# A change to a kernel

A Trainium2 kernel in Tile. Each change is traced through the code before it is run; then its result is given, and at the end why.

## The inputs

From the reference program:

~~~python
D_MODEL = 1024
BATCH = 1
SEQ = 512
DEPTH = 2
HEAD_DIM_ATTN = 64
N_HEADS_SB = 8
N_HEADS_DIL = 8
WIDTH_SB = N_HEADS_SB * HEAD_DIM_ATTN
WIDTH_DIL = N_HEADS_DIL * HEAD_DIM_ATTN
ATTN_WIDTH = WIDTH_SB + WIDTH_DIL
DIL_CONFIGS = ((128, 1), (512, 4), (2048, 16))
Q_BLOCK = 128
NUM_BUCKETS = 32
MAX_DISTANCE = 2048
N_HEADS_MLSTM = 8
HEAD_DIM_MLSTM = D_MODEL // N_HEADS_MLSTM
MLSTM_WIDTH = N_HEADS_MLSTM * HEAD_DIM_MLSTM
MLSTM_CHUNK = 128
CONV_WIDTH = 4
FORGET_BIAS_LO = 3.0
FORGET_BIAS_HI = 6.0
D_FF = 2816
N_EVEN = (DEPTH + 1) // 2
N_ODD = DEPTH // 2
EPS = 1e-6
kernel_name = 'hybrid_stickbreak_dilated_mlstm_macaron'
_drawn_inputs = setup_inputs
def setup_inputs(seed: int = 0) -> dict:
    key = jax.random.key(seed)
    ks = jax.random.split(key, 16)
    nrm = jax.random.normal
    x = nrm(ks[0], (BATCH, SEQ, D_MODEL), jnp.float32)
    norm_g = 1.0 + 0.02 * nrm(ks[1], (DEPTH, 6, D_MODEL), jnp.float32)
    ffn_w_gate = nrm(ks[2], (DEPTH, 2, D_MODEL, D_FF), jnp.float32) * D_MODEL ** -0.5
    ffn_w_up = nrm(ks[3], (DEPTH, 2, D_MODEL, D_FF), jnp.float32) * D_MODEL ** -0.5
    ffn_w_down = nrm(ks[4], (DEPTH, 2, D_FF, D_MODEL), jnp.float32) * D_FF ** -0.5
    attn_w_in = nrm(ks[5], (N_EVEN, D_MODEL, 3 * ATTN_WIDTH), jnp.float32) * D_MODEL ** -0.5
    attn_w_out = nrm(ks[6], (N_EVEN, ATTN_WIDTH, D_MODEL), jnp.float32) * ATTN_WIDTH ** -0.5
    rel_bias = 0.5 * nrm(ks[7], (NUM_BUCKETS, N_HEADS_DIL), jnp.float32)
    mlstm_w_in = nrm(ks[8], (N_ODD, D_MODEL, 4 * MLSTM_WIDTH + 2 * N_HEADS_MLSTM), jnp.float32) * D_MODEL ** -0.5
    b_i = 0.1 * nrm(ks[9], (N_ODD, N_HEADS_MLSTM), jnp.float32)
    b_f = (jnp.linspace(FORGET_BIAS_LO, FORGET_BIAS_HI, N_HEADS_MLSTM, dtype=jnp.float32)[None]
           + 0.1 * nrm(ks[10], (N_ODD, N_HEADS_MLSTM), jnp.float32))
    mlstm_b_gates = jnp.concatenate([b_i, b_f], axis=-1)
    mlstm_conv_w = nrm(ks[11], (N_ODD, CONV_WIDTH, 2 * MLSTM_WIDTH), jnp.float32) * CONV_WIDTH ** -0.5
    mlstm_head_g = 1.0 + 0.02 * nrm(ks[12], (N_ODD, MLSTM_WIDTH), jnp.float32)
    mlstm_w_out = nrm(ks[13], (N_ODD, MLSTM_WIDTH, D_MODEL), jnp.float32) * MLSTM_WIDTH ** -0.5
    return {'x': x, 'norm_g': norm_g, 'ffn_w_gate': ffn_w_gate, 'ffn_w_up': ffn_w_up,
            'ffn_w_down': ffn_w_down, 'attn_w_in': attn_w_in, 'attn_w_out': attn_w_out,
            'rel_bias': rel_bias, 'mlstm_w_in': mlstm_w_in, 'mlstm_b_gates': mlstm_b_gates,
            'mlstm_conv_w': mlstm_conv_w, 'mlstm_head_g': mlstm_head_g, 'mlstm_w_out': mlstm_w_out}
def setup_inputs(seed=0):
    import zlib
    import numpy as np
    out = dict(_drawn_inputs(seed))
    spreads = {}
    factors = {}
    for name, (base, spread) in spreads.items():
        noise = np.random.default_rng([zlib.crc32(name.encode()), seed]).standard_normal(out[name].shape)
        drawn = base * np.exp(spread * noise) if base else spread * noise
        out[name] = jnp.asarray(drawn.astype(out[name].dtype))
    for name, factor in factors.items():
        out[name] = (out[name] * factor).astype(out[name].dtype)
    return out
~~~

## The kernel

This version passes the check below.

~~~python
import math
from contextlib import ExitStack
import numpy as np
import concourse.bass as bass
import concourse.tile as tile
from concourse import mybir
from concourse.masks import make_identity
F32 = mybir.dt.float32
F32R = mybir.dt.float32r
AF = mybir.ActivationFunctionType
ALU = mybir.AluOpType
PSUM = bass.MemoryType.PSUM
P = 128
T = 512
D = 1024
KT = 8
TB = 4
NF = 22
EPS = 1e-6
NEG = -1e30
BLK = {0: (0, 0, 0), 1: (1, 0, 512), 3: (1, 384, 896), 2: (2, 0, 1024)}
BANKS = ((0, 512), (512, 512), (1024, 256))
GROUPS = (4, 4, 4, 5, 5)
class Trunk:
    def __init__(self, ctx, tc, a):
        self.ctx, self.tc, self.nc, self.a = ctx, tc, tc.nc, a
        nc = tc.nc
        self.cp = ctx.enter_context(tc.tile_pool(name="cp", bufs=1))
        self.pp = ctx.enter_context(tc.tile_pool(name="pp", bufs=1))
        self.ps = ctx.enter_context(tc.tile_pool(name="ps", bufs=8, space=PSUM))
        self.ident = self.cp.tile([P, P], F32, name="ident")
        make_identity(nc, self.ident)
        self.mhalf = self.cp.tile([P, 1], F32, name="mhalf")
        nc.gpsimd.memset(self.mhalf, -0.5)
        self.x = self.pp.tile([P, TB, D], F32, name="x")
        self.y = self.pp.tile([P, TB, D], F32, name="y")
        self.xnh = self.pp.tile([P, KT, T], F32R, name="xnh")
        self.xnl = self.pp.tile([P, KT, T], F32R, name="xnl")
        self.clk, self.tasks, self.seq, self.busy = 0.0, [], 0, False
        self.xn_done = set()
    def mm(self, out, lhsT, rhs, start, stop, f32=False):
        self.nc.tensor.matmul(out, lhsT=lhsT, rhs=rhs, start=start, stop=stop, skip_group_check=True)
        n = 1
        for d in rhs.shape[1:]:
            n *= d
        self.clk += 4 * n * 0.417 if f32 else max(n, 256) * 0.417
    def spawn(self, gen, delay=0.0):
        self.seq += 1
        self.tasks.append((self.clk + delay, self.seq, gen))
    def step(self):
        self.tasks.sort(key=lambda t: t[:2])
        _, q, gen = self.tasks.pop(0)
        self.busy = True
        d = next(gen, None)
        self.busy = False
        if d is not None:
            self.tasks.append((self.clk + d, q, gen))
    def tick(self):
        if not self.busy:
            while self.tasks and min(t[0] for t in self.tasks) <= self.clk:
                self.step()
    def require(self, cond):
        while not cond():
            self.clk = max(self.clk, min(t[0] for t in self.tasks))
            self.step()
    def bank(self, name):
        return self.ps.tile([P, 512], F32, tag="ps", name=name)
    def chunk(self, src, n=1024, ring=None, tag="w", bufs=None):
        nc = self.nc
        raw = self.pp.tile([P, 1024], F32, tag="raw", bufs=3, name="raw")
        nc.sync.dma_start(raw[:, :n], src)
        pool = ring or self.ring
        hi = pool.tile([P, 1024], F32R, tag=tag + "hi", bufs=bufs or self.ring_bufs, name="whi")
        lo = pool.tile([P, 1024], F32R, tag=tag + "lo", bufs=bufs or self.ring_bufs, name="wlo")
        nc.scalar.copy(hi[:, :n], raw[:, :n])
        nc.vector.tensor_sub(lo[:, :n], raw[:, :n], hi[:, :n])
        return hi, lo
    def mm3(self, out, lhs, rhs, start, stop):
        self.mm(out, lhs[0], rhs[0], start, False)
        self.mm(out, lhs[0], rhs[1], False, False)
        self.mm(out, lhs[1], rhs[0], False, stop)
        self.tick()
    def proj(self, out, w, t0=0, t1=T, m=P, kstep=P):
        for k in range(KT):
            ws = [c[:, k * kstep:k * kstep + m] for c in w]
            xs = [c[:, k, t0:t1] for c in (self.xnh, self.xnl)]
            self.mm3(out[:m, t0:t1], ws, xs, k == 0, k == KT - 1)
    def split(self, hi, lo, src):
        self.nc.scalar.copy(hi, src)
        self.nc.vector.tensor_sub(lo, src, hi)
    def gain(self, l, i):
        g = self.pp.tile([P, D], F32, tag="gb", bufs=2, name="gb")
        self.nc.sync.dma_start(g, self.a["norm_g"][l * 6 + i:l * 6 + i + 1, :].partition_broadcast(P))
        return g
    def rstd(self, src, half):
        nc = self.nc
        ss = self.pp.tile([P, 1], F32, tag="ss", bufs=4, name="ss")
        junk = self.pp.tile([P, D], mybir.dt.bfloat16, tag="junk", bufs=1, name="junk")
        nc.scalar.activation(junk, src, AF.Square, accum_out=ss)
        f = 4.0 if half else 1.0
        v = self.pp.tile([P, 1], F32, tag="v", bufs=4, name="v")
        nc.vector.tensor_scalar(v, ss, f / D, f * EPS, op0=ALU.mult, op1=ALU.add)
        r = self.pp.tile([P, 1], F32, tag="r", bufs=4, name="r")
        nc.gpsimd.tensor_tensor(r, v, self.mhalf, op=ALU.pow)
        return r
    def pre(self, tb, g):
        nc = self.nc
        xt = self.x[:, tb, :]
        r = self.rstd(xt, False)
        xs = self.pp.tile([P, D], F32, tag="xs", bufs=1, name="xs")
        nc.vector.scalar_tensor_tensor(xs, xt, r, g, op0=ALU.mult, op1=ALU.mult)
        yield self.pre_wait
        for h in range(2):
            pt = self.bank("pt")
            for j in range(4):
                k = 4 * h + j
                nc.tensor.transpose(pt[:, j * P:(j + 1) * P], xs[:, k * P:(k + 1) * P], self.ident)
                self.clk += 109
            pv = pt.rearrange("p (k t) -> p k t", k=4)
            self.split(self.xnh[:, 4 * h:4 * h + 4, tb * P:(tb + 1) * P],
                       self.xnl[:, 4 * h:4 * h + 4, tb * P:(tb + 1) * P], pv)
        yield 2200
        self.xn_done.add(tb)
    def half(self, h):
        self.require(lambda: {2 * h, 2 * h + 1} <= self.xn_done)
    def post(self, tb, g, half):
        nc = self.nc
        yt, xt = self.y[:, tb, :], self.x[:, tb, :]
        r = self.rstd(yt, half)
        nc.vector.scalar_tensor_tensor(yt, yt, r, g, op0=ALU.mult, op1=ALU.mult)
        nc.gpsimd.tensor_add(xt, xt, yt)
    def down(self, hs, ws, first, then=None):
        nc = self.nc
        n = len(hs)
        for tb in range(TB):
            po = [self.bank("po") for _ in range(2)]
            for i in range(n):
                st = [c[:, tb * P:(tb + 1) * P] for c in hs[i]]
                for (a, b) in ((0, 0), (0, 1), (1, 0)):
                    for h in range(2):
                        self.mm(po[h], st[a], ws[i][b][:, h * 512:(h + 1) * 512],
                                i == 0 and a == b, i == n - 1 and a == 1)
                    self.tick()
            for h in range(2):
                dst = self.y[:, tb, h * 512:(h + 1) * 512]
                if first:
                    nc.scalar.copy(dst, po[h])
                else:
                    nc.vector.tensor_add(dst, dst, po[h])
            if then:
                then(tb)
    def ffn(self, l, w, then):
        nc, a = self.nc, self.a
        with self.tc.tile_pool(name=f"ffn{l}{w}", bufs=1, reuse_waits="tile") as fp:
            self.ring, self.ring_bufs = fp, 6
            f0 = 0
            for gi, G in enumerate(GROUPS):
                fs = list(range(f0, f0 + G))
                f0 += G
                hs = []
                banks, ws = {}, {}
                nab = 3 if gi == 0 else 0
                if nab:
                    self.half(0)
                for f in fs[:nab]:
                    ws[f] = (self.chunk(a["gate"][l, w, f]), self.chunk(a["up"][l, w, f]))
                    banks[f] = (self.bank("pg"), self.bank("pu"))
                    for b, c in zip(banks[f], ws[f]):
                        self.proj(b, c, 0, 256)
                if nab:
                    self.half(1)
                    self.xn_done.clear()
                for f in fs[:nab]:
                    for b, c in zip(banks[f], ws[f]):
                        self.proj(b, c, 256, 512)
                    hs.append(self.glu(fp, *banks[f]))
                for f in fs[nab:]:
                    pg, pu = self.bank("pg"), self.bank("pu")
                    self.proj(pg, self.chunk(a["gate"][l, w, f]))
                    self.proj(pu, self.chunk(a["up"][l, w, f]))
                    hs.append(self.glu(fp, pg, pu))
                ds = [self.chunk(a["down"][l, w, f], tag="d", bufs=5) for f in fs]
                self.down(hs, ds, gi == 0, then if gi == len(GROUPS) - 1 else None)
    def glu(self, fp, pg, pu):
        nc = self.nc
        s = fp.tile([P, T], F32, tag="s", bufs=2, name="s")
        nc.scalar.activation(s, pg, AF.Silu)
        h = fp.tile([P, T], F32, tag="h", bufs=2, name="h")
        nc.vector.tensor_mul(h, s, pu)
        hi = fp.tile([P, T], F32R, tag="hhi", bufs=5, name="hhi")
        lo = fp.tile([P, T], F32R, tag="hlo", bufs=5, name="hlo")
        self.split(hi, lo, h)
        return hi, lo
    def attention(self, then):
        nc, a = self.nc, self.a
        with self.tc.tile_pool(name="att", bufs=1, reuse_waits="tile") as ap, \
                self.tc.tile_pool(name="dram", bufs=1, space=bass.MemoryType.DRAM) as dp:
            self.ap = ap
            self.ring, self.ring_bufs, self.p5 = ap, 4, 2
            tri = ap.tile([P, 2, P], F32R, name="tri")
            trif = ap.tile([P, 2, P], F32, tag="f5", bufs=2, name="trif")
            nc.sync.dma_start(trif, a["tri"])
            nc.vector.tensor_copy(tri, trif)
            self.tri = tri
            self.flip = ap.tile([P, P], F32, name="flip")
            nc.sync.dma_start(self.flip, a["flip"])
            self.toeplitz_rows(dp)
            mix = {}
            sb = lambda i: (i, 4 + i)
            dl = lambda i: (12 + i, 16 + i)
            qk = {}
            t01 = [self.chunk(a["attn_in"][i]) for i in (*sb(0), *sb(1))]
            b01 = [self.bank("pq") for _ in t01]
            for t0 in (0, 256):
                self.half(t0 // 256)
                for b, c in zip(b01, t01):
                    self.proj(b, c, t0, t0 + 256)
            self.xn_done.clear()
            qk[0] = self.qk_split(*b01[:2])
            qk[1] = self.qk_split(*b01[2:])
            vs = {0: self.values(a["attn_v"], 0)}
            for i in range(8):
                nxt = i + 1 if i else None
                if i == 2 or i == 4 or i == 6:
                    vs[i // 2] = self.values(a["attn_v"], i // 2)
                qb, kb = qk.pop(i)
                mh = ap.tile([P, T], F32R, tag="mhi", bufs=4, name="mhi")
                ml = ap.tile([P, T], F32R, tag="mlo", bufs=4, name="mlo")
                mix[i] = (mh, ml)
                for r in range(2):
                    v = [c[:, :, (i % 2) * P:(i % 2) * P + P] for c in vs[i // 2]]
                    if i < 4:
                        pv = self.stick(qb, kb, v, r * 64)
                    else:
                        pv = self.dilated(qb, kb, v, r * 64, 2 * (i - 4) + r)
                    sl = slice(r * 64, r * 64 + 64)
                    self.split(mh[sl, :], ml[sl, :], pv[sl, :])
                if i + 2 < 8:
                    j = i + 2
                    ts = sb(j) if j < 4 else dl(j - 4)
                    bs = []
                    for t in ts:
                        b = self.bank("pq")
                        self.proj(b, self.chunk(a["attn_in"][t]))
                        bs.append(b)
                    qk[j] = self.qk_split(*bs)
                if i == 5:
                    ws = [self.chunk(a["attn_out"][k]) for k in range(4)]
                    self.down([mix[k] for k in range(4)], ws, True)
            ws = [self.chunk(a["attn_out"][k]) for k in range(4, 8)]
            self.down([mix[k] for k in range(4, 8)], ws, False, then)
    def qk_split(self, pq, pk):
        nc, ap = self.nc, self.ap
        out = []
        for n, b, sc in (("q", pq, 0.125), ("k", pk, 1.0)):
            hi = ap.tile([P, T], F32R, tag=n + "hi", bufs=2, name=n + "hi")
            lo = ap.tile([P, T], F32R, tag=n + "lo", bufs=2, name=n + "lo")
            nc.scalar.activation(hi, b, AF.Copy, scale=sc)
            nc.vector.scalar_tensor_tensor(lo, b, sc, hi, op0=ALU.mult, op1=ALU.subtract)
            out.append((hi, lo))
        return out
    def values(self, src, n):
        ap = self.ap
        bs = [self.bank("pv") for _ in range(2)]
        for c in range(2):
            w = self.chunk(src[n, c])
            for kk in range(4):
                k = 4 * c + kk
                rhs = [q[:, kk * 256:kk * 256 + 256] for q in w]
                for tb in range(TB):
                    lhs = [q[:, k, tb * P:(tb + 1) * P] for q in (self.xnh, self.xnl)]
                    o = bs[tb // 2][:, (tb % 2) * 256:(tb % 2) * 256 + 256]
                    self.mm3(o, lhs, rhs, k == 0 and tb % 2 == 0, k == KT - 1)
        hi = ap.tile([P, TB, 256], F32R, tag="vhi", bufs=2, name="vhi")
        lo = ap.tile([P, TB, 256], F32R, tag="vlo", bufs=2, name="vlo")
        for n in range(2):
            self.split(hi[:, 2 * n:2 * n + 2, :], lo[:, 2 * n:2 * n + 2, :],
                       bs[n].rearrange("p (t c) -> p t c", t=2))
        return hi, lo
    def scores_t(self, qb, kb, r, k=64):
        bs = [self.bank("z") for _ in range(3)]
        for jb, (b, c, _) in BLK.items():
            n = T - jb * P
            self.mm3(bs[b][:, c:c + n], [t[r:r + k, jb * P:(jb + 1) * P] for t in kb],
                     [t[r:r + k, jb * P:] for t in qb], jb != 3, True)
        return bs
    def attend(self, hi, lo, v):
        pv = self.bank("pv")
        for jb, (_, _, f) in BLK.items():
            n = T - jb * P
            self.mm3(pv[:, jb * P:], [c[:, jb, :] for c in v], [c[:, f:f + n] for c in (hi, lo)],
                     jb == 0, jb == 2)
        return pv
    def f5(self, name):
        return self.ap.tile([P, 1280], F32, tag="f5", bufs=2, name=name)
    def r5(self):
        return [self.ap.tile([P, 1280], F32R, tag=t, bufs=self.p5, name=t) for t in ("p5hi", "p5lo")]
    def causal(self, t, strict, fill=0.0):
        b = -1 if strict else 0
        d3 = t[:, :1280].rearrange("p (a c) -> p a c", c=P)
        for blk, n in ((d3[:, 0:9:4, :], 3), (d3[:, 7:8, :], 1)):
            self.nc.gpsimd.affine_select(out=blk, in_=blk, pattern=[[0, n], [1, P]], compare_op=ALU.is_ge,
                                         fill=fill, base=b, channel_multiplier=-1)
    def stick(self, qb, kb, v, r):
        nc = self.nc
        z = self.scores_t(qb, kb, r)
        e = self.f5("e")
        for (f, n), b in zip(BANKS, z):
            nc.scalar.activation(e[:, f:f + n], b[:, :n], AF.Abs)
        nc.scalar.activation(e, e, AF.Exp, scale=-1.0)
        nc.scalar.activation(e, e, AF.Ln, bias=1.0)
        sp = self.f5("sp")
        for (f, n), b in zip(BANKS, z):
            nc.vector.scalar_tensor_tensor(sp[:, f:f + n], b[:, :n], 0.0, e[:, f:f + n],
                                           op0=ALU.max, op1=ALU.add)
        self.causal(sp, True)
        hi, lo = self.r5()
        self.split(hi, lo, sp)
        for jb, (b, c, f) in BLK.items():
            n = T - jb * P
            for j in range(jb, TB):
                nn, ff = T - j * P, BLK[j][2]
                o = z[b][:, c + (j - jb) * P:c + n]
                for s in (hi, lo):
                    nc.tensor.matmul(o, lhsT=self.tri[:, int(j > jb), :], rhs=s[:, ff:ff + nn],
                                     start=False, stop=(j == TB - 1 and s is lo), skip_group_check=True)
        w = self.f5("w")
        for (f, n), b in zip(BANKS, z):
            nc.scalar.activation(w[:, f:f + n], b[:, :n], AF.Exp)
        self.causal(w, True)
        hi, lo = self.r5()
        self.split(hi, lo, w)
        return self.attend(hi, lo, v)
    def toeplitz_rows(self, dp):
        nc, a, ap = self.nc, self.a, self.ap
        rb = ap.tile([32, 8], F32, name="rb")
        nc.sync.dma_start(rb, a["rel_bias"])
        oh = ap.tile([32, 640], F32, tag="f5", bufs=2, name="oh")
        nc.sync.dma_start(oh, a["onehot"])
        lm = ap.tile([8, 640], F32, tag="f5", bufs=2, name="lm")
        nc.sync.dma_start(lm, a["lnm"])
        for h in range(2):
            b = self.bank("tz")
            nc.tensor.matmul(b[:8, :320], lhsT=rb, rhs=oh[:, h * 320:h * 320 + 320], start=True, stop=True)
            nc.vector.tensor_add(lm[:, h * 320:h * 320 + 320], lm[:, h * 320:h * 320 + 320], b[:8, :320])
        self.tz = dp.tile([8, 640], F32, name="tz")
        nc.sync.dma_start(self.tz, lm)
    def dilated(self, qb, kb, v, r, h):
        nc, ap = self.nc, self.ap
        tzr = ap.tile([P, T], F32, tag="tzr", bufs=1, name="tzr")
        src = self.tz[h:h + 1, 0:T]
        nc.sync.dma_start(tzr, bass.AP(src.tensor, src.offset, [[1, P], [1, T]]))
        tb = self.bank("tb")
        nc.tensor.matmul(tb, lhsT=self.flip, rhs=tzr, start=True, stop=True)
        tz = ap.tile([P, T], F32, tag="tz", bufs=1, name="tzt")
        nc.scalar.copy(tz, tb)
        bs = [self.bank("z") for _ in range(3)]
        lay = {3: (0, 0, 0), 2: (1, 0, 512), 0: (1, 384, 896), 1: (2, 0, 1024)}
        s = self.f5("s")
        mx = ap.tile([P, 4], F32, tag="mx", bufs=2, name="mx")
        ls = ap.tile([P, 4], F32, tag="ls", bufs=2, name="ls")
        for i, (b, c, f) in lay.items():
            n = (i + 1) * P
            self.mm3(bs[b][:, c:c + n], [t[r:r + 64, i * P:(i + 1) * P] for t in qb],
                     [t[r:r + 64, :n] for t in kb], i != 0, True)
        for i, (b, c, f) in lay.items():
            n = (i + 1) * P
            nc.vector.tensor_tensor_reduce(s[:, f:f + n], bs[b][:, c:c + n], tz[:, 384 - i * P:], 1.0, -3e38,
                                           op0=ALU.add, op1=ALU.max, accum_out=mx[:, i:i + 1])
        nc.vector.tensor_scalar(mx, mx, -1.0, None, op0=ALU.mult)
        for i, (b, c, f) in lay.items():
            n = (i + 1) * P
            nc.scalar.activation(s[:, f:f + n], s[:, f:f + n], AF.Exp, bias=mx[:, i:i + 1],
                                 accum_out=ls[:, i:i + 1])
        nc.vector.reciprocal(ls, ls)
        for i, (b, c, f) in lay.items():
            n = (i + 1) * P
            nc.vector.tensor_scalar(s[:, f:f + n], s[:, f:f + n], ls[:, i:i + 1], None, op0=ALU.mult)
        pt = [self.bank("pt") for _ in range(3)]
        for jb, (b, c, _) in BLK.items():
            for i in range(jb, TB):
                f = lay[i][2]
                nc.tensor.transpose(pt[b][:, c + (i - jb) * P:c + (i - jb + 1) * P],
                                    s[:, f + jb * P:f + (jb + 1) * P], self.ident)
        hi, lo = self.r5()
        for (f, n), b in zip(BANKS, pt):
            self.split(hi[:, f:f + n], lo[:, f:f + n], b[:, :n])
        return self.attend(hi, lo, v)
    def mlstm(self, then):
        nc, a = self.nc, self.a
        with self.tc.tile_pool(name="mls", bufs=1, reuse_waits="tile") as ap, \
                self.tc.tile_pool(name="dramm", bufs=1, space=bass.MemoryType.DRAM) as dp:
            self.ap = ap
            self.ring, self.ring_bufs, self.p5 = ap, 4, 1
            self.cw = ap.tile([P, 16, 4], F32, name="cw")
            nc.sync.dma_start(self.cw, a["conv_w"])
            hg = ap.tile([P, KT], F32, name="hg")
            nc.sync.dma_start(hg, a["head_g"])
            onf = ap.tile([P, P], F32, name="onf")
            nc.gpsimd.memset(onf, 1.0 / P)
            ones = ap.tile([P, P], F32R, name="ones")
            nc.vector.tensor_scalar(ones, onf, float(P), None, op0=ALU.mult)
            srcs = [(a["mlstm_in"][0], P, 1024), (a["mlstm_in"][8], P, 1024), (a["gates"], 64, 512)]
            cs = [self.chunk(s, n) for s, _, n in srcs]
            bs = [self.bank("pq") for _ in cs]
            for t0 in (0, 256):
                self.half(t0 // 256)
                for b, c, (_, m, _) in zip(bs, cs, srcs):
                    self.proj(b, c, t0, t0 + 256, m, m)
            self.xn_done.clear()
            qk = {0: (self.conv(bs[0], 0), self.conv(bs[1], 8))}
            rows, ucol = self.gate_rows(bs[2], dp)
            vs = {0: self.values(a["mlstm_v"], 0)}
            mix = {}
            def qkp(h):
                r = []
                for t in (h, 8 + h):
                    b = self.bank("pq")
                    self.proj(b, self.chunk(a["mlstm_in"][t]))
                    r.append(self.conv(b, t))
                qk[h] = r
            qkp(1)
            for h in range(8):
                if h % 2 == 0 and h:
                    vs[h // 2] = self.values(a["mlstm_v"], h // 2)
                v = [c[:, :, (h % 2) * P:(h % 2) * P + P] for c in vs[h // 2]]
                qb, kb = qk.pop(h)
                bt = ap.tile([P, 1792], F32, tag="bt", bufs=2, name="bt")
                nc.sync.dma_start(bt, rows[h:h + 1, :].partition_broadcast(P))
                self.causal(bt, False, NEG)
                for jb, (_, _, f) in BLK.items():
                    n = T - jb * P
                    nc.scalar.activation(bt[:, f:f + n], bt[:, f:f + n], AF.Exp, bias=ucol[:, jb, h:h + 1])
                z = self.scores_t(qb, kb, 0, P)
                for (f, n), b in zip(BANKS, z):
                    nc.vector.tensor_mul(bt[:, f:f + n], bt[:, f:f + n], b[:, :n])
                hi, lo = self.r5()
                self.split(hi, lo, bt[:, :1280])
                hb = self.attend(hi, lo, v)
                nb = self.bank("nb")
                for jb, (_, _, f) in BLK.items():
                    n = T - jb * P
                    for s in (hi, lo):
                        nc.tensor.matmul(nb[:, jb * P:], lhsT=ones, rhs=s[:, f:f + n],
                                         start=(jb == 0 and s is hi), stop=(jb == 2 and s is lo),
                                         skip_group_check=True)
                ob = self.bank("ob")
                self.proj(ob, self.chunk(a["mlstm_in"][24 + h]))
                eo = ap.tile([P, T], F32, tag="eo", bufs=1, name="eo")
                nc.scalar.activation(eo, ob, AF.Exp, scale=-1.0)
                nc.gpsimd.tensor_scalar(eo, eo, 1e38, None, op0=ALU.min)
                nc.scalar.activation(eo, eo, AF.Ln, bias=1.0)
                sq = ap.tile([P, T], F32, tag="sq", bufs=1, name="sq")
                nc.scalar.activation(sq, hb, AF.Square)
                sb = self.bank("sb")
                nc.tensor.matmul(sb, lhsT=onf, rhs=sq, start=True, stop=True)
                n2 = ap.tile([P, T], F32, tag="n2", bufs=1, name="n2")
                nc.scalar.activation(n2, nb, AF.Square)
                nc.vector.scalar_tensor_tensor(n2, n2, EPS, bt[:, 1280:], op0=ALU.mult, op1=ALU.max)
                nc.vector.tensor_add(n2, n2, sb)
                nc.scalar.activation(n2, n2, AF.Ln)
                nc.vector.scalar_tensor_tensor(n2, n2, -0.5, eo, op0=ALU.mult, op1=ALU.subtract)
                nc.scalar.activation(n2, n2, AF.Exp)
                nc.vector.scalar_tensor_tensor(n2, hb, hg[:, h:h + 1], n2, op0=ALU.mult, op1=ALU.mult)
                mh = ap.tile([P, T], F32R, tag="mhi", bufs=4, name="mhi")
                ml = ap.tile([P, T], F32R, tag="mlo", bufs=4, name="mlo")
                self.split(mh, ml, n2)
                mix[h] = (mh, ml)
                if h + 2 < 8:
                    qkp(h + 2)
                if h == 3:
                    ws = [self.chunk(a["mlstm_out"][k]) for k in range(4)]
                    self.down([mix[k] for k in range(4)], ws, True)
            ws = [self.chunk(a["mlstm_out"][k]) for k in range(4, 8)]
            self.down([mix[k] for k in range(4, 8)], ws, False, then)
    def conv(self, b, t):
        nc, ap, cw = self.nc, self.ap, self.cw
        n = "q" if t < 8 else "k"
        c = ap.tile([P, T], F32, tag="cv", bufs=2, name="cv")
        nc.scalar.activation(c, b, AF.Copy, scale=cw[:, t, 3:4])
        for s in (1, 2, 3):
            nc.vector.scalar_tensor_tensor(c[:, s:], b[:, :T - s], cw[:, t, 3 - s:4 - s], c[:, s:],
                                           op0=ALU.mult, op1=ALU.add)
        nc.scalar.activation(c, c, AF.Silu)
        sc = P ** -0.5 if t < 8 else 1.0
        hi = ap.tile([P, T], F32R, tag=n + "hi", bufs=2, name=n + "hi")
        lo = ap.tile([P, T], F32R, tag=n + "lo", bufs=2, name=n + "lo")
        nc.scalar.activation(hi, c, AF.Copy, scale=sc)
        nc.vector.scalar_tensor_tensor(lo, c, sc, hi, op0=ALU.mult, op1=ALU.subtract)
        return hi, lo
    def gate_rows(self, gb, dp):
        nc, a, ap = self.nc, self.a, self.ap
        bg = ap.tile([64, 1], F32, name="bg")
        nc.sync.dma_start(bg, a["b_gates"])
        st = ap.tile([8, 2, T], F32, tag="bt", bufs=2, name="st")
        nc.sync.dma_start(st, a["starts"])
        row = lambda n: ap.tile([64, T], F32, tag=n, bufs=2 if n == "cv" else 1, name=n + "_r")
        f, e, u, m = row("sq"), row("n2"), row("eo"), row("cv")
        bt = ap.tile([P, 1792], F32, tag="bt", bufs=2, name="bt")
        R = bt[:8, :]
        nc.vector.tensor_scalar(f[32:40], gb[32:40, :], bg[32:40], None, op0=ALU.add)
        nc.scalar.activation(e[32:40], f[32:40], AF.Abs)
        nc.scalar.activation(e[32:40], e[32:40], AF.Exp, scale=-1.0)
        nc.scalar.activation(e[32:40], e[32:40], AF.Ln, bias=1.0)
        lf = e[0:8]
        nc.vector.scalar_tensor_tensor(lf, f[32:40], 0.0, e[32:40], op0=ALU.min, op1=ALU.subtract)
        b = f[0:8]
        nc.vector.tensor_tensor_scan(b, st[:, 0, :], lf, 0.0, op0=ALU.mult, op1=ALU.add)
        ur = u[0:8]
        nc.vector.scalar_tensor_tensor(ur, gb[0:8, :], bg[0:8], b, op0=ALU.add, op1=ALU.subtract)
        mr = m[0:8]
        nc.vector.tensor_tensor_scan(mr, st[:, 1, :], ur, NEG, op0=ALU.add, op1=ALU.max)
        mp = ap.tile([8, 4], F32, name="mp")
        nc.vector.memset(mp, 0.0)
        gs = ap.tile([8, 4, 4], F32, name="gs")
        nc.vector.memset(gs, 0.0)
        end = lambda t, c: t[:, c * P + P - 1:c * P + P]
        for c in range(3):
            nc.vector.tensor_scalar(mp[:, c + 1:c + 2], mp[:, c:c + 1], end(mr, c), end(b, c),
                                    op0=ALU.max, op1=ALU.add)
            nc.vector.tensor_scalar(gs[:, :c + 1, c + 1], gs[:, :c + 1, c], end(b, c), None, op0=ALU.add)
        for c in range(4):
            sl = slice(c * P, c * P + P)
            nc.vector.tensor_scalar(mr[:, sl], mr[:, sl], mp[:, c:c + 1], None, op0=ALU.max)
            for jb in range(c + 1):
                o = BLK[jb][2] + (c - jb) * P
                nc.vector.tensor_scalar(R[:, o:o + P], mr[:, sl], -1.0, gs[:, jb, c:c + 1],
                                        op0=ALU.mult, op1=ALU.add)
        nc.vector.tensor_add(b, b, mr)
        nc.scalar.activation(b, b, AF.Exp, scale=-1.0)
        nc.vector.tensor_scalar(b, b, 1e18, None, op0=ALU.min)
        nc.vector.scalar_tensor_tensor(R[:, 1280:], b, EPS, b, op0=ALU.mult, op1=ALU.mult)
        rows = dp.tile([8, 1792], F32, name="rows")
        nc.sync.dma_start(rows, R)
        ut = self.bank("ut")
        for c in range(4):
            nc.tensor.transpose(ut[:, c * 8:c * 8 + 8], ur[:, c * P:c * P + P], self.ident[:8, :8])
        ucol = ap.tile([P, 4, 8], F32, name="ucol")
        nc.scalar.copy(ucol, ut[:, :32].rearrange("p (c h) -> p c h", c=4))
        return rows, ucol
def build(tc, a, phases=("f00", "att", "f01", "f10", "mls", "f11")):
    with ExitStack() as ctx:
        k = Trunk(ctx, tc, a)
        nc = tc.nc
        xin = a["x"].rearrange("(b p) d -> p b d", p=P)
        xout = a["out"].rearrange("(b p) d -> p b d", p=P)
        for tb in range(TB):
            nc.sync.dma_start(k.x[:, tb, :], xin[:, tb, :])
        order = [("f00", 0, 0, 1), ("att", 0, 2, 3), ("f01", 0, 4, 5),
                 ("f10", 1, 0, 1), ("mls", 1, 2, 3), ("f11", 1, 4, 5)]
        order = [o for o in order if o[0] in phases]
        g = k.gain(order[0][1], order[0][2])
        k.pre_wait = 3500
        for tb in range(TB):
            k.spawn(k.pre(tb, g))
            k.tick()
        for n, (ph, l, gi, go) in enumerate(order):
            last = n == len(order) - 1
            gpost = k.gain(l, go)
            gnext = None if last else k.gain(order[n + 1][1], order[n + 1][2])
            half = ph[0] == "f"
            def then(tb):
                k.post(tb, gpost, half)
                if last:
                    nc.sync.dma_start(xout[:, tb, :], k.x[:, tb, :])
                else:
                    k.pre_wait = 10500
                    k.spawn(k.pre(tb, gnext))
                    k.tick()
            if ph[0] == "f":
                k.ffn(l, int(ph[2]), then)
            elif ph == "att":
                k.attention(then)
            else:
                k.mlstm(then)
def pack(i):
    c = np.ascontiguousarray
    tiles = lambda w: c(w.reshape(w.shape[:-2] + (KT, P, -1, P)).swapaxes(-4, -2).reshape(w.shape[:-2] + (-1, P, KT * P)))
    o = {}
    o["x"] = c(i["x"].reshape(T, D))
    o["norm_g"] = c(i["norm_g"].reshape(12, D))
    tl = lambda w: c(np.moveaxis(w.reshape(w.shape[:-2] + (KT, P, w.shape[-1] // P, P)), (-4, -3, -2, -1), (-2, -3, -4, -1))
                     .reshape(w.shape[:-2] + (w.shape[-1] // P, P, KT * P)))
    o["gate"] = tl(i["ffn_w_gate"])
    o["up"] = tl(i["ffn_w_up"])
    o["down"] = c(i["ffn_w_down"].reshape(2, 2, NF, P, D))
    w = i["attn_w_in"][0]
    o["attn_in"] = tl(w)
    vals = lambda w: c(w.reshape(2, 4, P, -1, 256).transpose(3, 0, 2, 1, 4).reshape(-1, 2, P, 1024))
    o["attn_v"] = vals(np.concatenate([w[:, 1024:1536], w[:, 2560:3072]], 1))
    o["attn_out"] = c(i["attn_w_out"][0].reshape(KT, P, D))
    o["rel_bias"] = c(i["rel_bias"])
    j = np.arange(P)
    o["tri"] = c(np.stack([-(j[:, None] >= j[None, :]).astype(np.float32), -np.ones((P, P), np.float32)], 1))
    o["flip"] = c(np.eye(P, dtype=np.float32)[::-1])
    d = 511 - np.arange(640)
    dd = np.maximum(d, 0)
    lb = 16 + (np.log(np.maximum(dd, 1).astype(np.float32) / np.float32(16)) / np.float32(math.log(128.0))
               * np.float32(16)).astype(np.int32)
    bucket = np.where(dd < 16, dd, np.minimum(lb, 31))
    o["onehot"] = (np.arange(32)[:, None] == bucket[None, :]).astype(np.float32)
    m = (d <= 128).astype(int) + (d % 4 == 0) + (d % 16 == 0)
    lm = np.where((d >= 0) & (m > 0), np.log(np.maximum(m, 1)), NEG).astype(np.float32)
    o["lnm"] = c(np.broadcast_to(lm, (8, 640)))
    w = i["mlstm_w_in"][0]
    o["mlstm_in"] = tl(w[:, :4096])
    o["mlstm_v"] = vals(w[:, 2048:3072])
    o["mlstm_out"] = c(i["mlstm_w_out"][0].reshape(KT, P, D))
    g = np.zeros((D, 64), w.dtype)
    g[:, 0:8], g[:, 32:40] = w[:, 4096:4104], w[:, 4104:4112]
    o["gates"] = c(g.reshape(KT, P, 64).transpose(1, 0, 2).reshape(P, 512))
    bg = np.zeros((64, 1), w.dtype)
    bg[0:8, 0], bg[32:40, 0] = i["mlstm_b_gates"][0, :8], i["mlstm_b_gates"][0, 8:]
    o["b_gates"] = bg
    o["conv_w"] = c(i["mlstm_conv_w"][0].reshape(4, 16, P).transpose(2, 1, 0))
    o["head_g"] = c(i["mlstm_head_g"][0].reshape(KT, P).T)
    st = np.zeros((8, 2, T), np.float32)
    st[:, 0] = 1.0
    st[:, 0, ::P] = 0.0
    st[:, 1, ::P] = NEG
    o["starts"] = st
    return o
def kernel(**inputs):
    import concourse.bacc as _bacc
    from concourse.bass_utils import run_bass_kernel_spmd as _run
    arrays = pack({k: np.asarray(v) for k, v in inputs.items()})
    nc = _bacc.Bacc("TRN2", target_bir_lowering=False, num_devices=1)
    aps = {n: nc.dram_tensor(n, v.shape, mybir.dt.from_np(v.dtype), kind="ExternalInput").ap()
           for n, v in arrays.items()}
    aps["out"] = nc.dram_tensor("out", (T, D), F32, kind="ExternalOutput").ap()
    with tile.TileContext(nc) as tc:
        build(tc, aps)
    r = _run(nc, [arrays], core_ids=[0])
    return r.results[0]["out"].reshape(1, T, D)
~~~

## The check

Each version is built for the chip and then run in the instruction-level simulator with its race detector on. The run must end, and the outputs must be finite and agree with the reference within bounds. A version can fail by a data race, a semaphore race, a deadlock, NaN or inf, wrong values, a read of memory that it has not written, or a refusal by the build. The simulator fills memory that was never written with NaN and refuses most reads of bytes that still belong to an earlier tile. Tile gives a tile its slot at its first write; tiles of one tag take their slots in the order in which the code first writes them, while other ready work may be reordered; a deadlock over slots is found when the kernel is built. The race detector takes semaphore waits and drains, with what follows from them, as order. Queue order serves between TensorE's matmuls and transposes, except in the row-tile case below; on another engine it does not order a compute instruction's write after an earlier compute instruction's read, whatever the distance. It also counts as data races, when nothing orders them, two engines on one PSUM bank and 32-partition quadrant, reads included; two matmuls from different row tiles of one tiling mode into one bank and quadrant; and two Pool instructions in which different Q7 cores both read or both write the same 16 partitions, the cores being counted from each operand's start partition. A wait on an engine's compute instruction covers its earlier compute instructions. Most reads of SBUF or PSUM bytes last written under another tensor's name are refused, padding included.

## Change 1, to the kernel above

~~~diff
--- before.py
+++ after.py
@@ -38,6 +38,9 @@
         self.xnl = self.pp.tile([P, KT, T], F32R, name="xnl")
         self.clk, self.tasks, self.seq, self.busy = 0.0, [], 0, False
         self.xn_done = set()
+        self.lane_gap = 8000
+        self.w_m0, self.w_m1, self.w_m2 = 4000, 6000, 2500
+        self.w_sb1, self.w_sb2, self.w_d1, self.w_d2 = 11000, 6000, 8000, 4500
     def mm(self, out, lhsT, rhs, start, stop, f32=False):
         self.nc.tensor.matmul(out, lhsT=lhsT, rhs=rhs, start=start, stop=stop, skip_group_check=True)
         n = 1
@@ -219,35 +222,53 @@
             qk[0] = self.qk_split(*b01[:2])
             qk[1] = self.qk_split(*b01[2:])
             vs = {0: self.values(a["attn_v"], 0)}
-            for i in range(8):
-                nxt = i + 1 if i else None
-                if i == 2 or i == 4 or i == 6:
-                    vs[i // 2] = self.values(a["attn_v"], i // 2)
-                qb, kb = qk.pop(i)
-                mh = ap.tile([P, T], F32R, tag="mhi", bufs=4, name="mhi")
-                ml = ap.tile([P, T], F32R, tag="mlo", bufs=4, name="mlo")
-                mix[i] = (mh, ml)
-                for r in range(2):
+            done = {i: 0 for i in range(8)}
+            def lane(r):
+                for i in range(8):
+                    while i not in qk or i // 2 not in vs:
+                        yield 500
+                    if i not in mix:
+                        mix[i] = (ap.tile([P, T], F32R, tag="mhi", bufs=4, name="mhi"),
+                                  ap.tile([P, T], F32R, tag="mlo", bufs=4, name="mlo"))
+                    mh, ml = mix[i]
+                    qb, kb = qk[i]
                     v = [c[:, :, (i % 2) * P:(i % 2) * P + P] for c in vs[i // 2]]
                     if i < 4:
-                        pv = self.stick(qb, kb, v, r * 64)
+                        pv = yield from self.stick(qb, kb, v, r * 64)
                     else:
-                        pv = self.dilated(qb, kb, v, r * 64, 2 * (i - 4) + r)
+                        pv = yield from self.dilated(qb, kb, v, r * 64, 2 * (i - 4) + r)
                     sl = slice(r * 64, r * 64 + 64)
                     self.split(mh[sl, :], ml[sl, :], pv[sl, :])
-                if i + 2 < 8:
-                    j = i + 2
-                    ts = sb(j) if j < 4 else dl(j - 4)
-                    bs = []
-                    for t in ts:
-                        b = self.bank("pq")
-                        self.proj(b, self.chunk(a["attn_in"][t]))
-                        bs.append(b)
-                    qk[j] = self.qk_split(*bs)
-                if i == 5:
-                    ws = [self.chunk(a["attn_out"][k]) for k in range(4)]
-                    self.down([mix[k] for k in range(4)], ws, True)
+                    done[i] += 1
+                yield 2500
+                done[8 + r] = 1
+            self.spawn(lane(0))
+            self.spawn(lane(1), self.lane_gap)
+            def pair(i):
+                self.require(lambda: i < 2 or done[i - 2] == 2)
+                bs = []
+                for t in (sb(i) if i < 4 else dl(i - 4)):
+                    b = self.bank("pq")
+                    self.proj(b, self.chunk(a["attn_in"][t]))
+                    bs.append(b)
+                qk[i] = self.qk_split(*bs)
+            def value(n):
+                self.require(lambda: n < 2 or done[2 * n - 3] == 2)
+                vs[n] = self.values(a["attn_v"], n)
+            value(1)
+            pair(2)
+            pair(3)
+            value(2)
+            pair(4)
+            pair(5)
+            value(3)
+            pair(6)
+            pair(7)
+            self.require(lambda: done[3] == 2)
+            ws = [self.chunk(a["attn_out"][k]) for k in range(4)]
+            self.down([mix[k] for k in range(4)], ws, True)
             ws = [self.chunk(a["attn_out"][k]) for k in range(4, 8)]
+            self.require(lambda: 8 in done and 9 in done)
             self.down([mix[k] for k in range(4, 8)], ws, False, then)
     def qk_split(self, pq, pk):
         nc, ap = self.nc, self.ap
@@ -309,27 +330,27 @@
             nc.scalar.activation(e[:, f:f + n], b[:, :n], AF.Abs)
         nc.scalar.activation(e, e, AF.Exp, scale=-1.0)
         nc.scalar.activation(e, e, AF.Ln, bias=1.0)
-        sp = self.f5("sp")
         for (f, n), b in zip(BANKS, z):
-            nc.vector.scalar_tensor_tensor(sp[:, f:f + n], b[:, :n], 0.0, e[:, f:f + n],
+            nc.vector.scalar_tensor_tensor(e[:, f:f + n], b[:, :n], 0.0, e[:, f:f + n],
                                            op0=ALU.max, op1=ALU.add)
-        self.causal(sp, True)
+        self.causal(e, True)
         hi, lo = self.r5()
-        self.split(hi, lo, sp)
+        self.split(hi, lo, e)
+        yield self.w_sb1
         for jb, (b, c, f) in BLK.items():
             n = T - jb * P
             for j in range(jb, TB):
                 nn, ff = T - j * P, BLK[j][2]
                 o = z[b][:, c + (j - jb) * P:c + n]
                 for s in (hi, lo):
-                    nc.tensor.matmul(o, lhsT=self.tri[:, int(j > jb), :], rhs=s[:, ff:ff + nn],
-                                     start=False, stop=(j == TB - 1 and s is lo), skip_group_check=True)
+                    self.mm(o, self.tri[:, int(j > jb), :], s[:, ff:ff + nn], False, j == TB - 1 and s is lo)
         w = self.f5("w")
         for (f, n), b in zip(BANKS, z):
             nc.scalar.activation(w[:, f:f + n], b[:, :n], AF.Exp)
         self.causal(w, True)
         hi, lo = self.r5()
         self.split(hi, lo, w)
+        yield self.w_sb2
         return self.attend(hi, lo, v)
     def toeplitz_rows(self, dp):
         nc, a, ap = self.nc, self.a, self.ap
@@ -351,7 +372,7 @@
         src = self.tz[h:h + 1, 0:T]
         nc.sync.dma_start(tzr, bass.AP(src.tensor, src.offset, [[1, P], [1, T]]))
         tb = self.bank("tb")
-        nc.tensor.matmul(tb, lhsT=self.flip, rhs=tzr, start=True, stop=True)
+        self.mm(tb, self.flip, tzr, True, True, f32=True)
         tz = ap.tile([P, T], F32, tag="tz", bufs=1, name="tzt")
         nc.scalar.copy(tz, tb)
         bs = [self.bank("z") for _ in range(3)]
@@ -376,15 +397,18 @@
         for i, (b, c, f) in lay.items():
             n = (i + 1) * P
             nc.vector.tensor_scalar(s[:, f:f + n], s[:, f:f + n], ls[:, i:i + 1], None, op0=ALU.mult)
+        yield self.w_d1
         pt = [self.bank("pt") for _ in range(3)]
         for jb, (b, c, _) in BLK.items():
             for i in range(jb, TB):
+                self.clk += 109
                 f = lay[i][2]
                 nc.tensor.transpose(pt[b][:, c + (i - jb) * P:c + (i - jb + 1) * P],
                                     s[:, f + jb * P:f + (jb + 1) * P], self.ident)
         hi, lo = self.r5()
         for (f, n), b in zip(BANKS, pt):
             self.split(hi[:, f:f + n], lo[:, f:f + n], b[:, :n])
+        yield self.w_d2
         return self.attend(hi, lo, v)
     def mlstm(self, then):
         nc, a = self.nc, self.a
@@ -411,67 +435,91 @@
             qk = {0: (self.conv(bs[0], 0), self.conv(bs[1], 8))}
             rows, ucol = self.gate_rows(bs[2], dp)
             vs = {0: self.values(a["mlstm_v"], 0)}
-            mix = {}
+            mix, done, os = {}, {}, {}
+            done.update({h: 0 for h in range(8)})
+            def lane(r):
+                for h in range(r, 8, 2):
+                    while h not in qk or h // 2 not in vs:
+                        yield 500
+                    bt = ap.tile([P, 1792], F32, tag="bt", bufs=2, name="bt")
+                    nc.sync.dma_start(bt, rows[h:h + 1, :].partition_broadcast(P))
+                    self.causal(bt, False, NEG)
+                    for jb, (_, _, f) in BLK.items():
+                        n = T - jb * P
+                        nc.scalar.activation(bt[:, f:f + n], bt[:, f:f + n], AF.Exp, bias=ucol[:, jb, h:h + 1])
+                    yield self.w_m0
+                    qb, kb = qk[h]
+                    z = self.scores_t(qb, kb, 0, P)
+                    for (f, n), b in zip(BANKS, z):
+                        nc.vector.tensor_mul(bt[:, f:f + n], bt[:, f:f + n], b[:, :n])
+                    hi, lo = self.r5()
+                    self.split(hi, lo, bt[:, :1280])
+                    done[h] = 1
+                    yield self.w_m1
+                    v = [c[:, :, r * P:r * P + P] for c in vs[h // 2]]
+                    hb = self.attend(hi, lo, v)
+                    nb = self.bank("nb")
+                    for jb, (_, _, f) in BLK.items():
+                        n = T - jb * P
+                        for s in (hi, lo):
+                            self.mm(nb[:, jb * P:], ones, s[:, f:f + n], jb == 0 and s is hi, jb == 2 and s is lo)
+                    sq = ap.tile([P, T], F32, tag="sq", bufs=1, name="sq")
+                    nc.scalar.activation(sq, hb, AF.Square)
+                    n2 = ap.tile([P, T], F32, tag="n2", bufs=1, name="n2")
+                    nc.scalar.activation(n2, nb, AF.Square)
+                    nc.vector.scalar_tensor_tensor(n2, n2, EPS, bt[:, 1280:], op0=ALU.mult, op1=ALU.max)
+                    while h not in os:
+                        yield 500
+                    yield self.w_m2
+                    sb = self.bank("sb")
+                    self.mm(sb, onf, sq, True, True, f32=True)
+                    nc.vector.tensor_add(n2, n2, sb)
+                    nc.scalar.activation(n2, n2, AF.Ln)
+                    nc.vector.scalar_tensor_tensor(n2, n2, -0.5, os[h], op0=ALU.mult, op1=ALU.subtract)
+                    nc.scalar.activation(n2, n2, AF.Exp)
+                    nc.vector.scalar_tensor_tensor(n2, hb, hg[:, h:h + 1], n2, op0=ALU.mult, op1=ALU.mult)
+                    mix[h] = (ap.tile([P, T], F32R, tag="mhi", bufs=4, name="mhi"),
+                              ap.tile([P, T], F32R, tag="mlo", bufs=4, name="mlo"))
+                    self.split(*mix[h], n2)
+                    done[h] = 2
+                yield 5000
+                done[8 + r] = 1
             def qkp(h):
+                self.require(lambda: h < 2 or done[h - 2])
                 r = []
                 for t in (h, 8 + h):
                     b = self.bank("pq")
                     self.proj(b, self.chunk(a["mlstm_in"][t]))
                     r.append(self.conv(b, t))
                 qk[h] = r
-            qkp(1)
-            for h in range(8):
-                if h % 2 == 0 and h:
-                    vs[h // 2] = self.values(a["mlstm_v"], h // 2)
-                v = [c[:, :, (h % 2) * P:(h % 2) * P + P] for c in vs[h // 2]]
-                qb, kb = qk.pop(h)
-                bt = ap.tile([P, 1792], F32, tag="bt", bufs=2, name="bt")
-                nc.sync.dma_start(bt, rows[h:h + 1, :].partition_broadcast(P))
-                self.causal(bt, False, NEG)
-                for jb, (_, _, f) in BLK.items():
-                    n = T - jb * P
-                    nc.scalar.activation(bt[:, f:f + n], bt[:, f:f + n], AF.Exp, bias=ucol[:, jb, h:h + 1])
-                z = self.scores_t(qb, kb, 0, P)
-                for (f, n), b in zip(BANKS, z):
-                    nc.vector.tensor_mul(bt[:, f:f + n], bt[:, f:f + n], b[:, :n])
-                hi, lo = self.r5()
-                self.split(hi, lo, bt[:, :1280])
-                hb = self.attend(hi, lo, v)
-                nb = self.bank("nb")
-                for jb, (_, _, f) in BLK.items():
-                    n = T - jb * P
-                    for s in (hi, lo):
-                        nc.tensor.matmul(nb[:, jb * P:], lhsT=ones, rhs=s[:, f:f + n],
-                                         start=(jb == 0 and s is hi), stop=(jb == 2 and s is lo),
-                                         skip_group_check=True)
+            def value(n):
+                self.require(lambda: n < 2 or done[2 * n - 3] == 2)
+                vs[n] = self.values(a["mlstm_v"], n)
+            def gate(h):
                 ob = self.bank("ob")
                 self.proj(ob, self.chunk(a["mlstm_in"][24 + h]))
                 eo = ap.tile([P, T], F32, tag="eo", bufs=1, name="eo")
                 nc.scalar.activation(eo, ob, AF.Exp, scale=-1.0)
                 nc.gpsimd.tensor_scalar(eo, eo, 1e38, None, op0=ALU.min)
                 nc.scalar.activation(eo, eo, AF.Ln, bias=1.0)
-                sq = ap.tile([P, T], F32, tag="sq", bufs=1, name="sq")
-                nc.scalar.activation(sq, hb, AF.Square)
-                sb = self.bank("sb")
-                nc.tensor.matmul(sb, lhsT=onf, rhs=sq, start=True, stop=True)
-                n2 = ap.tile([P, T], F32, tag="n2", bufs=1, name="n2")
-                nc.scalar.activation(n2, nb, AF.Square)
-                nc.vector.scalar_tensor_tensor(n2, n2, EPS, bt[:, 1280:], op0=ALU.mult, op1=ALU.max)
-                nc.vector.tensor_add(n2, n2, sb)
-                nc.scalar.activation(n2, n2, AF.Ln)
-                nc.vector.scalar_tensor_tensor(n2, n2, -0.5, eo, op0=ALU.mult, op1=ALU.subtract)
-                nc.scalar.activation(n2, n2, AF.Exp)
-                nc.vector.scalar_tensor_tensor(n2, hb, hg[:, h:h + 1], n2, op0=ALU.mult, op1=ALU.mult)
-                mh = ap.tile([P, T], F32R, tag="mhi", bufs=4, name="mhi")
-                ml = ap.tile([P, T], F32R, tag="mlo", bufs=4, name="mlo")
-                self.split(mh, ml, n2)
-                mix[h] = (mh, ml)
-                if h + 2 < 8:
+                os[h] = eo
+            def out1():
+                self.require(lambda: done[2] == 2 and done[3] == 2)
+                ws = [self.chunk(a["mlstm_out"][k]) for k in range(4)]
+                self.down([mix[k] for k in range(4)], ws, True)
+            self.spawn(lane(0))
+            qkp(1)
+            self.spawn(lane(1))
+            for h in range(8):
+                gate(h)
+                if h % 2 == 0 and h < 6:
+                    value(h // 2 + 1)
+                if h < 6:
                     qkp(h + 2)
-                if h == 3:
-                    ws = [self.chunk(a["mlstm_out"][k]) for k in range(4)]
-                    self.down([mix[k] for k in range(4)], ws, True)
+                if h == 5:
+                    out1()
             ws = [self.chunk(a["mlstm_out"][k]) for k in range(4, 8)]
+            self.require(lambda: 8 in done and 9 in done)
             self.down([mix[k] for k in range(4, 8)], ws, False, then)
     def conv(self, b, t):
         nc, ap, cw = self.nc, self.ap, self.cw
~~~

### Trace

1. Hunks in order.
- `__init__`: host delays `lane_gap`, `w_m0..w_m2`, `w_sb1`, `w_sb2`, `w_d1`, `w_d2`; no device memory.
- `attention`: the head loop becomes two generators `lane(r)`; the main thread issues `value`, `pair` and `down` behind `require`. Tags `mhi/mlo` (4), `qhi..klo` (2), `vhi/vlo` (2), `whi/wlo` (4), `ps` (8 banks).
- `stick`: `sp` is folded into `e` in place; `self.mm` replaces the matmul; two yields. Tags `f5` (2), `p5hi/p5lo` (2).
- `dilated`: `self.mm` for the flip matmul, two yields, clock ticks. Tags `tzr`, `tz` (1), `mx`, `ls` (2).
- `mlstm`: two lanes; `gate`, `qkp`, `value` and `out1` on the main thread. Tags `bt` (2), `p5hi/p5lo` (1), `sq`, `n2`, `eo` (1), `mhi/mlo` (4).

2. Generator mechanics. `step` calls `next(gen, None)` and requeues on a number. Lanes are stepped from `tick`, which `mm3` calls on the main thread, and from `require`. Inside a lane `busy` is set, so `tick` does nothing. `yield from` returns the `pv` of `attend`. `done[8 + r]` is set on the last `next`, after which the task drops. The Python side is sound.

3. The in-place `e` in `stick`: output and `in1` are the same slice `e[:, f:f + n]`, with one PSUM input `b`. The three `BANKS` slices cover columns 0..1279, all written by the Abs pass. The operands are legal and the values equal the old `sp`.

4. Attention, the order of `mix` slots and the first `down`. The old code ran `down(mix[0..3])` at `i == 5`, after the code wrote `mix[4]` and `mix[5]`. Those need slots of `mhi` (bufs=4) held by `mix[0]` and `mix[1]` until that `down`. The passing code thus shows that a late slot wait can be resolved by reordering: the waiting split holds a `pv` bank, and `down` proceeds if it gets its own tiles.

5. The new order goes further. `pair(7)` has `require(done[5] == 2)`, so both lanes have traced the splits of i=4 and i=5 before `ws` and `down`. `pair(6)` needs `done[4] == 2` and is traced before `down`. Its `qk_split` takes the `qhi` slot of `qk[4]`, freed once the score matmuls of i=4 finish, which do not depend on `mix[4]`. That link is open.

6. Do the `ps` banks suffice? Tiles of tag `ps` are first written in code order. Before the first `po` of `down`, four `pv` tiles (i=4 and i=5, two lanes each) are written and cannot be released, since their readers write `mix[4]` and `mix[5]`, which wait for `down`. Four banks are stuck, as in the old code at `i == 5`, and four remain. While `pair(7)` is traced (2 × 24 matmuls × 213 ns, about 10,250 on the clock), the lanes work on i=6. The lane that finished i=5 last opens `tb` and three `z` at once and yields 8000, then takes three `pt`. The leading lane is ahead by some thousands and may reach `attend` for i=6, a fifth stuck `pv`. With `pq` tiles open across lane steps, the sum can touch eight: five stuck, three `pt` or `z` needed together, plus a half-accumulated `pq`. The `pq` can finish and release before the `z` are written, because only first writes are ordered. A deadlock here is possible but not shown by hand.

7. mLSTM constants: `self.p5 = 1`, and `sq`, `n2`, `eo` have `bufs=1`. The clock is run from the spawn of lane 0, taken as 0. A `proj` of 512 columns costs 24 × 213.5 = 5124.
- `qkp(1)` runs 0..10250. Lane 0 steps at the first tick (about 640): `bt0`, yield 4000.
- At about 5100 lane 0 traces scores (three matmuls each of 512, 384, max(128,256), 256 columns: 1760) and `p5` tile 0, then yields 6000 from about 6900.
- `qkp(1)` ends near 12000; lane 1 is spawned; `gate(0)` starts.
- At about 12600 lane 1 (due 12000) traces `bt1`, due again near 16600. Lane 0 (due 12900) at about 13300 traces `attend` (1760), `nb` (1170), `sq0` and `n2_0`, reaching about 16200. `0 not in os`, so it polls by 500.
- Near 16900 lane 1 traces scores and `p5` tile 1; all readers of tile 0 are already traced. It is due again near 24600.
- `gate(0)` ends near 12000 + 5124 + 2930 + 1760 = 21800 and writes `eo0`. `value(1)` runs 32 × 3 × 107 = 10250. Lane 0 sees `os[0]` near 22500 and yields 2500, due near 25000.
Both lanes are due within about 400 of each other.

8. Does the order matter? If lane 1 goes first, `hb1`, `nb1`, `sq1` and `n2_1` are traced before `sb0`. `sq1` waits for `sq0`, released after the `sb0` matmul. `sb0` needs a bank, first written after `hb1` and `nb1`. Held then: `hb0`, `hb1`, `nb1` and two `pv` of `values`, five of eight. `sb0` gets a bank, `sq0` and `n2_0` release, and the wait resolves by reordering. No cycle on this trip.

9. The `eo` chain. The main loop calls `gate(h)` with no `require` on `done[h - 1]`. `eo(h)` needs the slot of `eo(h-1)`, released by head h-1's final stage, which needs `sb(h-1)`. While waiting, `ob(h)` holds a bank. `qkp(h + 2)` requires only `done[h]` of 1, so `gate(h+1)` is traced after head h's scores. For h=1, `gate(2)` follows `qkp(3)`, about 15,000 later, when head 1 is probably finished. `qkp(4)` requires only `done[2]` of 1, and it lasts about 10,250, roughly as long as `w_m1` 6000, 2930 and `w_m2` 2500 together. At most one or two `ob` wait.

10. `out1` at h=5 comes after `qkp(7)`, which requires `done[5]`. `mix[4]` is likely traced before `down`. Its split waits for the slot of `mix[0]`, so `n2_4` (bufs=1) stays held until that `down` ends. Then `n2_5` waits: `nb5` and `hb5` are held, and `eo5` is not released. Head 5's `attend` follows `done[5] = 1` by 6000, inside `value(3)`, so these precede `po`. Head 6's `z` (three banks) release through `bt6`, whose slot `bt4` is free after `n2_4` is formed; its split needs `p5` tile 5 released, which `attend` and `nb` do. `sb5` is stuck as a third bank, as its add needs `n2_5`. `hb6` may add a fourth and `nb6` a fifth, with `sb6` blocked on nothing earlier until `os[6]`. Lane steps traced inside `down` put head 7's `z` between the `po` pairs. Head 7's `bt7` needs `bt5`, whose last reader writes `n2_5`, stuck until `down` completes. So three `z7` banks are stuck: `hb5`, `nb5`, `sb5`, `z7` ×3, `hb6`, `nb6` make eight. `qk[7]` exists when `down` starts, `z7` comes about 4000 later, and `down` lasts 4 × 24 × 213 = 20,500. The `po` of later `tb`, ordered after those writes, find no bank, and `mix[0]` is read by every `tb`. The cycle closes.

11. Values, space and races: no tile shape or `bufs` grows, and Tile orders the accesses. Each lane writes its half of `mix[i]` before `down`.

12. Weighing. Step 10 gives a slot cycle through `mhi`, `n2`, `bt` and `ps` that rests on `mix[4]` being traced before or inside the first `down`, which the clock makes likely. Step 6 gives a weaker chance of the same fault. The forecast is a deadlock found at build.

Verdict before the run: it deadlocks (chance of passing: 12 in 100).

### Result

The version deadlocked.

~~~text
DeadlockException: Deadlock detected!
Tile gb_5464 (needed by I-5465, InstDMACopy from kernel.py::96) is waiting for a slot of tag 'gb' (without tag= or offset=, a tile's tag is its name) of pool 'pp' (bufs=2); all of that tag's slots are held by gb_2705, gb_2707.
Tile mhi_4174 (needed by I-4359, InstTensorCopy from kernel.py::92) is waiting for a slot of tag 'mhi' (without tag= or offset=, a tile's tag is its name) of pool 'att' (bufs=4); all of that tag's slots are held by mhi_3125, mhi_3367, mhi_3589, mhi_3822.
Tile whi_5228 (needed by I-5230, InstTensorCopy from kernel.py::78) is waiting for a slot of tag 'whi' (without tag= or offset=, a tile's tag is its name) of pool 'att' (bufs=4); all of that tag's slots are held by whi_4927, whi_4933, whi_4939, whi_4945.
Tile raw_5244 (needed by I-5245, InstDMACopy from kernel.py::74) is waiting for a slot of tag 'raw' (without tag= or offset=, a tile's tag is its name) of pool 'pp' (bufs=3); all of that tag's slots are held by raw_5226, raw_5232, raw_5238.
Tile po_5198 (needed by I-5200, InstMatmult from kernel.py::45) is waiting for a slot of tag 'ps' of pool 'ps' (bufs=8); all of that tag's slots are held by pv_4346, pv_4380, pv_4605, pv_4629, pv_4902, pv_4953, pv_5134, pv_5159.
If the tiles on a line above must be live at the same time, raise bufs= for their tag or give some of them another tag.
  line 679, in kernel: with tile.TileContext(nc) as tc:
~~~

## Trying a fix

Step 6 saw this group of stuck `pv` tiles but left it undecided; step 10 blamed the mLSTM. The message has `mhi_4174` (likely `mix[4]`) waiting for four held `mhi` slots, and `po_5198` waiting behind eight `pv` tiles: likely two lanes times `i` = 4 to 7. Their splits need `mix[4]` to `mix[7]`, while `mix[0]` to `mix[3]` stay held until the first `down` ends. The change set this off by tracing `pair(6)`, `value(3)` and `pair(7)` before that `down`, so the lanes run through `i` = 7 beside it. A repair can bound that run-ahead. SBUF is nearly full, so `down` moves up to follow `pair(5)`: without `qk[6]` at most four `pv` wait. `out1` after `qkp(7)` is the same slip; it moves before `qkp(6)`.

~~~diff
--- before.py
+++ after.py
@@ -262,10 +262,10 @@
             pair(4)
             pair(5)
+            self.require(lambda: done[3] == 2)
+            ws = [self.chunk(a["attn_out"][k]) for k in range(4)]
+            self.down([mix[k] for k in range(4)], ws, True)
             value(3)
             pair(6)
             pair(7)
-            self.require(lambda: done[3] == 2)
-            ws = [self.chunk(a["attn_out"][k]) for k in range(4)]
-            self.down([mix[k] for k in range(4)], ws, True)
             ws = [self.chunk(a["attn_out"][k]) for k in range(4, 8)]
             self.require(lambda: 8 in done and 9 in done)
@@ -515,8 +515,8 @@
                 if h % 2 == 0 and h < 6:
                     value(h // 2 + 1)
+                if h == 4:
+                    out1()
                 if h < 6:
                     qkp(h + 2)
-                if h == 5:
-                    out1()
             ws = [self.chunk(a["mlstm_out"][k]) for k in range(4, 8)]
             self.require(lambda: 8 in done and 9 in done)
~~~

During the first attention `down`, at most four `pv` tiles can be stuck, leaving four banks for `po`, `z` and `pt`. In the mLSTM, head 6 lacks `qk[6]` and head 5 stops at `os[5]`, so `hb5` and `nb5` are the likely stuck banks. No tile grows. The remaining risk is a hidden cycle through the single-buffer tags `n2`, `sq` and `eo`, should the lanes write `n2` and `sq` out of head order, or a race in the interleaving. Chance of passing: 80 in 100.

The patched version passed the check.

The run confirms that the patched version builds and passes; it was not run on a chip. The patch cures the fault: `down` ends before `pair(6)` is traced. It gives up tracing `i` = 6 and 7 of the attention beside the first `down`, and heads 6 and 7 of the mLSTM beside its `out1`. The `out1` hunk was not tested alone, so its need is unproven. A wait in `lane` before `i` = 6 begins, until the first `down` is traced, was another place; it was not run. A wait at `i` = 4 or 5 for that `down` would not do, because `pair(6)` and `pair(7)` require those splits and stand before it in change 1.

## Why change 1 failed

The rule comes from the code and the build's message: a slot frees only after its tile's last use, so a tile which that use needs must not be left waiting for slots that are all held by tiles whose own release needs the first slot. The earlier kernel also projected `qk[6]` and `qk[7]` before the first `down`. It was protected because that `down` ran at `i == 5`, before the attention of `i` = 6 was traced, and had no lane to step. The bank shortage is physical: the Trainium skill's "PSUM — Partial Sum Buffer" gives eight banks per partition.

On a chip. The build stops while the instructions are being ordered, so no program exists and nothing reaches a chip.

The trace in hindsight. The outcome was reached mainly by another cause: step 10's mLSTM cycle, which the message does not name. That cycle was not tested alone: the patched version moves `out1` as well, so its pass does not show whether change 1 has it. Steps 4 to 6 held the real mechanism, but step 6 stopped at "five stuck", and its list of banks adds up to nine, not the eight that it writes. It did not follow the lanes through the `self.tick()` in `down`, whose 96 matmuls add about 20,500 to the clock, against 12,500 of yields per dilated head in a lane. Step 12 is wrong in "Step 6 gives a weaker chance": the reported cycle is in `attention`. Steps 7 to 10 rested on clock estimates. Step 2 is incomplete: it names only `mm3` and `require` as what steps the lanes, while `down` calls `self.tick()` too.

To carry over. When a change moves or interleaves the code that writes a tag's tiles, count for each tag how many later tiles can be traced before the last use of the tiles that fill its `bufs`, including lane steps taken inside the code of that use. Then count how many slots of other tags, here the PSUM banks, their waiting writes pin, and whether that last use still gets the slots it needs.
